# A change to a kernel

A Trainium2 kernel in raw Bass. Each change is traced through the code before it is run; then its result is given, and at the end why.

## The inputs

From the reference program:

~~~python
D_MODEL = 1024
BATCH = 1
SEQ = 2048
DEPTH = 2
DEC_BATCH = 8
DEC_SEQ = 4
PAST_LEN = 2048
PAGE_SIZE = 128
A_HEADS = 8
A_KV_HEADS = 2
A_GROUP = A_HEADS // A_KV_HEADS
A_HEAD_DIM = 64
WINDOW = 128
A_ROT_DIM = A_HEAD_DIM // 4
ROPE_THETA_A = 500000.0
B_HEADS = 4
B_DK = 128
B_DV = 128
RET_CHUNK = 128
ROPE_THETA_B = 10000.0
EPS = 1e-6
A_WIDTH = A_HEADS * A_HEAD_DIM
A_KV_WIDTH = A_KV_HEADS * A_HEAD_DIM
B_QK_WIDTH = B_HEADS * B_DK
B_V_WIDTH = B_HEADS * B_DV
MIX_WIDTH = A_WIDTH + B_V_WIDTH
SPLITS = (A_WIDTH, A_KV_WIDTH, A_KV_WIDTH, A_WIDTH, B_QK_WIDTH, B_QK_WIDTH, B_V_WIDTH, B_V_WIDTH)
IN_WIDTH = A_WIDTH + 2 * A_KV_WIDTH + A_WIDTH + 2 * B_QK_WIDTH + 2 * B_V_WIDTH
kernel_name = 'hymba_swa_sink_retention_step'
_drawn_inputs = setup_inputs
def setup_inputs(seed: int = 0) -> dict:
    key = jax.random.key(seed)
    ks = jax.random.split(key, 11)
    w_buf = min(WINDOW, PAST_LEN)
    f32 = jnp.float32
    return {
        'x_prompt': jax.random.normal(ks[0], (BATCH, SEQ, D_MODEL), f32),
        'x_sample': jax.random.normal(ks[1], (DEC_BATCH, DEC_SEQ, D_MODEL), f32),
        'cache_swa_k': jax.random.normal(ks[2], (DEPTH, DEC_BATCH, w_buf, A_KV_HEADS, A_HEAD_DIM), f32),
        'cache_swa_v': jax.random.normal(ks[3], (DEPTH, DEC_BATCH, w_buf, A_KV_HEADS, A_HEAD_DIM), f32),
        'state_ret': 0.5 * jax.random.normal(ks[4], (DEPTH, DEC_BATCH, B_HEADS, B_DK, B_DV), f32),
        'w_in': jax.random.normal(ks[5], (DEPTH, D_MODEL, IN_WIDTH), f32) * (D_MODEL ** -0.5),
        'w_out': jax.random.normal(ks[6], (DEPTH, MIX_WIDTH, D_MODEL), f32) * (MIX_WIDTH ** -0.5),
        'norm_g': 1.0 + 0.02 * jax.random.normal(ks[7], (DEPTH, D_MODEL), f32),
        'q_norm_g': 1.0 + 0.02 * jax.random.normal(ks[8], (DEPTH, A_HEAD_DIM), f32),
        'k_norm_g': 1.0 + 0.02 * jax.random.normal(ks[9], (DEPTH, A_HEAD_DIM), f32),
        'sinks': 0.5 * jax.random.normal(ks[10], (DEPTH, A_HEADS), f32),
    }
def setup_inputs(seed=0):
    import zlib
    import numpy as np
    out = dict(_drawn_inputs(seed))
    spreads = {}
    factors = {'q_norm_g': 8.0, 'sinks': 47.389}
    for name, (base, spread) in spreads.items():
        noise = np.random.default_rng([zlib.crc32(name.encode()), seed]).standard_normal(out[name].shape)
        drawn = base * np.exp(spread * noise) if base else spread * noise
        out[name] = jnp.asarray(drawn.astype(out[name].dtype))
    for name, factor in factors.items():
        out[name] = (out[name] * factor).astype(out[name].dtype)
    return out
~~~

## The kernel

This version passes the check below. Parts that the changes do not touch are left out, as marked.

~~~python
import concourse.bass as bass
from concourse import mybir
from contextlib import ExitStack
F32 = mybir.dt.float32
F16 = mybir.dt.float16
BF16 = mybir.dt.bfloat16
I32 = mybir.dt.int32
U16 = mybir.dt.uint16
ALU = mybir.AluOpType
ACT = mybir.ActivationFunctionType
AX = mybir.AxisListType
D_MODEL, SEQ, DEPTH, DEC_BATCH, DEC_SEQ, PAST = 1024, 2048, 2, 8, 4, 2048
# ... lines 13 to 20 left out
STEPS = TILES + 1
NS = DEC_BATCH * DEC_SEQ
ROWS = SEQ + NS
A_W, KV_W, B_W = A_HEADS * A_DIM, A_KV * A_DIM, B_HEADS * DK
# ... lines 25 to 106 left out
        self.sample = self.fixed and c == at
        self.first = self.fixed and c == (1 if at == 0 else 0)
# ... lines 109 to 111 left out
        self.c, self.i, self.at = c, i, at
# ... lines 113 to 118 left out
CV0 = 7
def mid(c, i=0):
    return Step(c, i, SAMPLE_AT)
# ... lines 122 to 130 left out
def early(c, i=0):
# ... lines 132 to 134 left out
def trunk(nc, x_prompt, x_sample, cache_k, cache_v, state_ret, w_in, w_out, norm_g, q_g, k_g, sinks,
          rope_ap, rope_as, rope_bp, rope_bs, mask_a, mask_s, decay, decay_s, cols, ident,
          y_p, y_s, nk_p, nv_p, nst_p, nk_s, nv_s, nst_s, mixed):
    with ExitStack() as ctx:
# ... lines 139 to 169 left out
        mq, mqq, minv, mdd = sb("mq", [P, 1]), sb("mqq", [P, 2]), sb("minv", [P, 2]), sb("mdd", [P, 2])
        xss, xms, xy, xt = (sb(n, [P, m]) for n, m in (("xss", 2), ("xms", 2), ("xy", 4), ("xt", 2)))
        ck = r1[:, 0:1024].rearrange("p (b c) -> p b c", c=KV_W)
        cv = r1[:, 1024:2048].rearrange("p (b c) -> p b c", c=KV_W)
# ... lines 174 to 209 left out
        pe_piece, act_piece, dve_piece = sem("pe_piece"), sem("act_piece"), sem("dve_piece")
# ... lines 211 to 213 left out
        a_qk, a_tk, a_te = sem("a_qk_ready"), sem("a_transposed"), sem("a_transposes_out")
# ... lines 215 to 225 left out
        ckv_ld, sts_ld = sem("cache_loaded"), sem("sample_state_loaded")
        mx_ld, x_ld = (sem("mixed_loaded0"), sem("mixed_loaded1")), (sem("x_loaded0"), sem("x_loaded1"))
        y_out = (sem("y_out0"), sem("y_out1"))
        o_sc, o_ms, o_tm, o_hi, o_lo = (sem(n) for n in (
            "o_scale", "o_scaled", "o_transposed", "o_hi", "o_lo"))
        h_sq, h_rs, h_xn, h_t, h_hi, h_lo = (sem(n) for n in (
# ... lines 232 to 236 left out
        ch_ou, ch_p, ch_h = sem("chain_o_unscale"), sem("chain_prologue"), sem("chain_h")
# ... lines 238 to 268 left out
        def piece(ph, L, s, p):
            if s.sample:
                return L * PIECES + PIECE0[ph] + 2 * s.at
            n = 3 if ph == "A" else 2
            if s.fixed and s.c < s.at:
                return L * PIECES + PIECE0[ph] + s.c * n + p
            return L * PIECES + PIECE0[ph] + 1 - n + s.v * n + p
# ... lines 276 to 295 left out
        def wparts(L, kind, k=KT, c=0):
# ... lines 297 to 328 left out
        def _(pe):
            def proj(ph, L, s, p, k0, k1):
# ... lines 331 to 333 left out
                if k0 == 0:
                    pe.wait_ge(dve_piece, j)
                    if ph == "O" and p == 0:
                        pe.wait_ge(o_lo, L * STEPS + s.v + 1)
                    if ph == "A" and p == 0:
                        pe.wait_ge(h_lo, L * STEPS + s.v + 1)
                for k in range(k0, k1):
                    for part, wpart in ((0, 0), (0, 1), (1, 0)):
                        if ph == "O":
# ... lines 343 to 351 left out
            def proj_sample(ph, L):
                s = Step(0) if ph == "A" else mid(SAMPLE_AT)
                j0 = piece(ph, L, s, 0)
                pe.wait_ge(dve_piece, j0 + 1 if ph == "A" else j0)
                if ph == "O":
                    pe.wait_ge(o_lo, L * STEPS + s.v + 1)
                if ph == "A":
                    pe.wait_ge(h_lo, L * STEPS + SAMPLE_AT + 1)
                for k in range(KT):
                    for part, wpart in ((0, 0), (0, 1), (1, 0)):
                        lhs = mT[s.par][:, k, part, 0:NS] if ph == "O" else hT[:, part, k, SEQ:SEQ + NS]
# ... lines 363 to 372 left out
            def a_T(L, s):
                if s.sample:
                    pe.wait_ge(a_qk, an(L, s) + 1)
                    alone(pe, ckv_ld, (L + 1) * 32)
                    pe.wait_ge(h_lo, (L + 1) * STEPS)
# ... lines 378 to 386 left out
                else:
                    if s.first:
                        pe.wait_ge(a_po, 2 * an(L, s))
                    pe.wait_ge(a_qk, an(L, s) + 1)
                    if not s.first:
# ... lines 392 to 397 left out
            def cached_keys(g):
                for q in range(DEC_BATCH):
                    last = nc.tensor.transpose(XX[q // 4][0:A_DIM, (q % 4) * P:(q % 4 + 1) * P],
                                               ck[:, q, g * A_DIM:(g + 1) * A_DIM], eye[:, :])
                return last
            def a_S(L, s, g):
# ... lines 404 to 429 left out
            def a_PT(L, s, g):
                if s.sample and g == 0:
                    pe.wait_ge(s_ce, L + 1)
                pe.wait_ge(a_ex, 2 * an(L, s) + g + 1)
                for q in range(8):
                    last = nc.tensor.transpose(XX[q // 4][:, (q % 4) * P:(q % 4 + 1) * P],
                                               prob[:, q * P:(q + 1) * P], eye[:, :])
                if s.sample:
                    last = nc.tensor.transpose(TK[0:NS, P:2 * P], prob[:, KEYS:KEYS + NS], eye[:, :])
                last.then_inc(a_pt, 1)
            def a_PV(L, s, g):
                n = an(L, s)
                if s.sample:
                    pe.wait_ge(a_po, 2 * n + g + 1)
                else:
                    pe.wait_ge(a_pl, 2 * tn(L, s) + g + 1)
                if not (s.sample and g == 0):
                    pe.wait_ge(a_mx, 2 * n + g)
                if s.sample:
                    for q in range(DEC_BATCH):
                        nc.tensor.matmul(OB[:, 0:A_DIM], pT[:, q * P:(q + 1) * P],
                                         cv[:, q, g * A_DIM:(g + 1) * A_DIM], start=(q == 0), stop=False)
                    o = A_W + KV_W + g * A_DIM
                    last = nc.tensor.matmul(OB[:, 0:A_DIM], pT[0:NS, KEYS:KEYS + P],
                                            land[0:NS, 0, o:o + A_DIM], start=False, stop=True)
                else:
                    for h in range(A_GROUP):
                        for q in range(2):
                            o = (h * 2 + q) * P
                            for e, ve in ((0, 0), (0, 1), (1, 0)):
                                last = nc.tensor.matmul(OB[:, h * A_DIM:(h + 1) * A_DIM], pT16[:, e, o:o + P],
                                                        v16[:, q, ve, h // 2 * A_DIM:(h // 2 + 1) * A_DIM],
                                                        start=(q == 0 and e == ve), stop=(q == 1 and e == 1))
                last.then_inc(a_pv, 1)
# ... lines 464 to 470 left out
            def b_ST(ph, L, s):
                r = s.rows
                if s.fixed and s.c == s.at + 1:
                    pe.wait_ge(b_su, bn(ph, L, s))
                pe.wait_ge(b_te, bn(ph, L, s) + 1)
                for h in range(2):
                    last = nc.tensor.matmul(S0[0:r, h * r:(h + 1) * r], qkT[:, (2 + h) * r:(3 + h) * r],
                                            qkT[:, h * r:(h + 1) * r], start=True, stop=True)
                last.then_inc(b_st, 1)
            def b_OS(ph, L, s):
# ... lines 481 to 483 left out
                if ph == "B0" and s.first:
# ... lines 485 to 491 left out
                for h in range(2):
                    v = land[0:r, b, 512 + h * P:512 + (h + 1) * P]
                    nc.tensor.matmul(OB[0:r, h * P:(h + 1) * P], stm[0:r, h * r:(h + 1) * r], v,
                                     start=True, stop=s.first)
# ... lines 496 to 499 left out
                    elif not s.first:
# ... lines 501 to 517 left out
            def o_Tm(L, s):
                if s.fixed and s.c == SAMPLE_AT + 1:
                    pe.wait_ge(o_lo, L * STEPS + s.v)
                alone(pe, o_ms, L * STEPS + s.v + 1)
                tr8(msc, m_banks(s), s.rows).then_inc(o_tm, 1)
            def h_T(L, s):
                n = hn(L, s)
                if not pro(L):
                    pe.wait_ge(h_lo, n)
                elif not (s.fixed and s.c < 2):
                    pe.wait_ge(h_lo, s.v - 1)
                alone(pe, h_xn, n + 1)
                tr8(xn_of(L, s), h_banks(L, s), s.rows).then_inc(h_t, 1)
            def step2(ph, L, s, f):
                for p in range(2):
                    for half in range(2):
                        proj(ph, L, s, p, half * KT // 2, (half + 1) * KT // 2)
                        for work in f[2 * p + half]:
                            work()
# ... lines 537 to 547 left out
                proj("A", L, s, 2, 3 * q, KT)
            def a_work(L, s, old=True):
                late = old and not (s - 2).sample
                def f0():
                    if old:
# ... lines 553 to 567 stand in the diff
                    a_S(L, s - 1, 1)
                return [f0, f1, f2, f3]
            def b_work(ph, L, s):
                return [[lambda: b_T(ph, L, s - 1)], [lambda: b_ST(ph, L, s - 1)],
                        [lambda: b_OS(ph, L, s - 1)], []]
# ... lines 573 to 579 left out
            def layer(L, last):
                E, F = Step(STEPS - 1), mid(STEPS - 1)
                T0, T1, S, T2 = (mid(c) for c in range(4))
                if not last:
                    pe.wait_ge(h_lo, (L + 1) * STEPS)
# ... lines 585 to 593 left out
                pe.wait_ge(w_lo, wparts(L, "B0"))
                step2("B0", L, T0, [
                    [lambda: a_PV(L, E - 1, 0), lambda: a_T(L, E), lambda: a_PT(L, E - 1, 1)],
                    [lambda: a_PV(L, E - 1, 1), lambda: a_S(L, E, 0)],
                    [],
# ... lines 599 to 606 stand in the diff
                        pe.wait_ge(w_lo, wparts(L, "B1"))
                        step2("B1", L, T0, b_work("B0", L, F + 1))
                        step2("B1", L, T1, b_work("B1", L, T1))
                    proj_sample(ph, L)
                    b_T(ph, L, T1)
                    step2(ph, L, T2, [
                        [lambda: b_ST(ph, L, T1)],
                        [lambda: b_OS(ph, L, T1), lambda: b_T(ph, L, S)],
                        [lambda: b_ST(ph, L, S)],
                        [lambda: b_OS(ph, L, S)]])
                    step2(ph, L, mid(4), b_work(ph, L, mid(4)))
                    with pe.Fori(0, (STEPS - 5) // 2 - hb(ph)) as i:
                        for c in (5, 6):
                            step2(ph, L, mid(c, i), b_work(ph, L, mid(c, i)))
                step2("B1", L, F - 1, b_work("B1", L, F - 1))
                step2("B1", L, F, [
                    [lambda: b_T("B1", L, F - 1)],
                    [lambda: b_ST("B1", L, F - 1), lambda: o_Tm(L, T0)],
                    [lambda: b_OS("B1", L, F - 1)],
                    [lambda: b_T("B1", L, F)]])
                pe.wait_ge(w_lo, wparts(L, "O"))
                step2("O", L, T0, [
                    [lambda: b_ST("B1", L, F), lambda: o_Tm(L, T1)],
                    [lambda: b_OS("B1", L, F)], [], []])
                def o_h(s):
                    return [] if last else [lambda: h_T(L, s)]
                def o_work(s):
# ... lines 634 to 641 stand in the diff
                step2("O", L, F - 1, o_work(F - 1))
                step2("O", L, F, o_work(F))
            with pe.Fori(0, DEPTH - 1) as L:
                layer(L, False)
            layer(DEPTH - 1, True)
        @block.vector
        def _(v):
# ... lines 649 to 664 left out
            def w_top(L, kind):
                n = 2 * wn(L, kind)
                v.wait_ge(ch_wm, n + 1)
                V.tensor_tensor(w_mx[:, :], w_mx[:, :], ones[:, :] if kind == "O" else g_cur[:, :],
# ... lines 669 to 676 left out
            def w_scale(L, kind):
# ... lines 678 to 681 left out
                V.tensor_scalar(w_gs[:, :], ones[:, :] if kind == "O" else g_cur[:, :], w_s[:, 0:1], None,
                                ALU.mult).then_inc(w_sc, 1)
                c = cs[kind]
                ch(V.tensor_scalar(c[:, 0:1], w_q[:, :], 1.0 if kind == "O" else 1.0 / H_SCALE, None, ALU.mult))
# ... lines 686 to 695 left out
            def w_gain(layer):
                src = g_all[:, layer, :] if isinstance(layer, int) else \
                    g_all[:, bass.ds(layer, 1), :].rearrange("p o k -> p (o k)")
                return V.tensor_copy(g_cur[:, :], src)
            def a_land_q(L, s):
# ... lines 701 to 707 left out
                if not s.sample:
                    last.then_inc(dve_piece, 1)
                V.tensor_reduce(ss[0:r, 0:8], sq[0:r, 0:A_W].rearrange("p (h d) -> p h d", d=A_DIM),
                                AX.X, ALU.add)
            def a_land_k(L, s):
# ... lines 713 to 721 left out
                if not s.sample:
                    last.then_inc(dve_piece, 1)
# ... lines 724 to 729 left out
            def a_rotate(L, s, ch):
# ... lines 731 to 733 left out
                tab = t_ras[0:r, :, :] if s.sample else (
                    t_rap[:, s.tile, :, :] if s.fixed else
                    t_rap[:, bass.ds(s.tile, 1), :, :].rearrange("p o c d -> p (o c) d"))
# ... lines 737 to 746 left out
                V.tensor_tensor(xb, rp1[0:r, :, 1, :], rp2[0:r, :, 0, :], ALU.add).then_inc(a_qk, 1)
# ... lines 748 to 754 left out
            def gate(ph, L, s, p, n, col):
# ... lines 756 to 762 left out
                V.scalar_tensor_tensor(out=th, in0=th, scalar=1.0, in1=src,
                                       op0=ALU.add, op1=ALU.mult).then_inc(dve_piece, 1)
# ... lines 765 to 783 left out
            def a_softmax(L, s, g):
# ... lines 785 to 799 left out
                else:
                    m = t_ma[:, 2 if s.first else s.par, :].bitcast(BF16)
# ... lines 802 to 845 left out
            def b_rope(ph, L, s):
                r, b = s.rows, lpar(ph, s)
                v.wait_ge(pe_piece, piece(ph, L, s, 0) + 1)
                tab = t_rbs[0:r, :, :] if s.sample else (
                    t_rbp[:, s.tile, :, :] if s.fixed else
                    t_rbp[:, bass.ds(s.tile, 1), :, :].rearrange("p o c d -> p (o c) d"))
# ... lines 852 to 862 left out
                else:
# ... lines 864 to 869 left out
                    last.then_inc(dve_piece, 1)
                    v.wait_ge(dve_piece, piece(ph, L, s, 0) + 2)
# ... lines 872 to 931 left out
            def o_scale(L, s):
                r, b = s.rows, s.par
                ch = Chain(v, ch_om, 2, L * STEPS + s.v)
                v.wait_ge(mx_ld[b], 16 * (L * (9 - b) + s.half + 1))
                ch(V.tensor_reduce(mq[0:r, :], mxt[0:r, b, :], AX.X, ALU.max, apply_absolute_value=True))
                ch(V.tensor_scalar(mqq[0:r, b:b + 1], mq[0:r, :], TOP, TINY, ALU.mult, ALU.max))
                V.reciprocal(minv[0:r, b:b + 1], mqq[0:r, b:b + 1]).then_inc(o_sc, 1)
                ch.end()
            def o_unscale(L, s):
                r, b = s.rows, s.par
                ch = Chain(v, ch_ou, 1, L * STEPS + s.v)
                ch(V.tensor_scalar(mdd[0:r, b:b + 1], mqq[0:r, b:b + 1], cs["O"][0:r, 0:1], None, ALU.mult))
                ch.end()
            def lo(ready, n, banks, r, dst):
                for q, bk in enumerate(banks):
                    v.wait_ge(ready, n + q + 1)
                    src = bk[:, :].rearrange("p (k t) -> p k t", t=P)[:, :, 0:r]
                    last = V.tensor_tensor(dst(1, q), src, dst(0, q), ALU.subtract)
                return last
            def o_mlo(L, s):
                m = mT[s.par]
                lo(o_hi, 2 * (L * STEPS + s.v), m_banks(s), s.rows,
                   lambda e, q: m[:, 4 * q:4 * q + 4, e, 0:s.rows]).then_inc(o_lo, 1)
            def h_lo_part(L, s):
                lo(h_hi, 2 * hn(L, s), h_banks(L, s), s.rows,
                   lambda e, q: hT[:, e, 4 * q:4 * q + 4, hcols(s)]).then_inc(h_lo, 1)
            def o_add(L, s, p):
                r, b = s.rows, s.par
                v.wait_ge(pe_piece, piece("O", L, s, p) + 1)
                if p == 0:
                    v.wait_ge(x_ld[b], 16 * (L * (9 - b) + s.half + 1))
                if s.sample:
                    for j in range(2 * p, 2 * p + 2):
                        x = xt_[0:r, b, j * 256:(j + 1) * 256]
                        last = V.scalar_tensor_tensor(out=x, in0=quarter("O", j)[:, 0:256], scalar=mdd[0:r, b:b + 1],
                                                      in1=x, op0=ALU.mult, op1=ALU.add)
                    if p == 1:
                        last.then_inc(dve_piece, 1)
                    return
                x = xt_[0:r, b, p * 512:(p + 1) * 512]
                V.scalar_tensor_tensor(out=x, in0=bank("O", s, p)[0:r, :], scalar=mdd[0:r, b:b + 1], in1=x,
                                       op0=ALU.mult, op1=ALU.add).then_inc(dve_piece, 1)
            def h_rstd(L, s):
                r, b = s.rows, s.par
                ch = Chain(v, ch_h, 1 + RSQRT_LINKS, L * STEPS + s.v)
                v.wait_ge(h_sq, hn(L, s) + 1)
                ch(V.tensor_scalar(xms[0:r, 0:1], xss[0:r, 0:1], 1.0 / D_MODEL, EPS, ALU.mult, ALU.add))
                y = xy[0:r, b:b + 1]
                rsqrt(ch, xms[0:r, 0:1], y, xt[0:r, 0:1])
                V.tensor_scalar(y, y, H_SCALE, None, ALU.mult).then_inc(h_rs, 1)
                ch.end()
# ... lines 983 to 991 left out
            E = Step(STEPS - 1)
            v.sem_inc(dve_piece, 1)
# ... lines 994 to 1004 left out
            for j in range(1, PAIRS + 1):
# ... lines 1006 to 1009 left out
                h_lo_part(-1, Step(2 * j - 2))
                h_lo_part(-1, Step(2 * j - 1))
# ... lines 1012 to 1020 left out
            h_lo_part(-1, E)
            v.wait_ge(c_ld, CONST_LOADS * 16)
            def layer(L, last):
                v.wait_ge(qk_ld, 32 * (L + 1))
                by_batch = sk_all[:, bass.ds(L, 1), :].rearrange("p o (g b h) -> p (o b) g h", g=A_KV, h=2)
# ... lines 1026 to 1028 left out
                V.tensor_copy(sks[:, :], sks_all[:, bass.ds(L, 1), :].rearrange("p o k -> p (o k)"))
                V.tensor_scalar(nsks[:, :], sks_all[:, bass.ds(L, 1), :].rearrange("p o k -> p (o k)"), -1.0,
# ... lines 1031 to 1066 left out
                for c in range(CV0):
# ... lines 1068 to 1075 left out
                with v.Fori(0, KT // 2) as i:
                    for c in (0, 1):
                        a_step(Step(CV0 + c, i), c + 2 * i)
                for c in range(CV0 + KT, STEPS):
                    a_step(Step(c))
                T0, T1, S, T2 = (mid(c) for c in range(4))
                F = mid(STEPS - 1)
                a_lo(L, E)
                a_plo(L, E - 1, 1)
                a_mix(L, E - 1, 1)
                a_vcopy(L, E)
                a_softmax(L, E, 0)
                V.memset(r1[:, 2048:2048 + 2 * 288], 0.0)
                b_rope("B0", L, T0)
                a_plo(L, E, 0)
                a_softmax(L, E, 1)
                gate("B0", L, T0, 1, 256, 768)
                a_mix(L, E, 0)
                b_rope("B0", L, T1)
                a_plo(L, E, 1)
                b_decay("B0", L, T0)
                a_mix(L, E, 1)
                gate("B0", L, T1, 1, 256, 768)
                b_state("B0", L, T0)
                b_mix("B0", L, T0)
                def b_step(ph, s, k=None):
                    nxt = "B1" if ph == "B0" else "O"
# ... lines 1103 to 1111 left out
                for ph, nxt in (("B0", "B1"), ("B1", "O")):
                    if ph == "B1":
                        b_decay("B0", L, F)
                        b_rope("B1", L, T0)
                        b_state("B0", L, F)
                        b_mix("B0", L, F)
                        gate("B1", L, T0, 1, 256, 768)
                        b_step("B1", T1)
                    b_rope(ph, L, S)
                    gate(ph, L, S, 1, 256, 768)
                    b_decay(ph, L, T1)
                    b_vbd(ph, L, S)
                    b_state(ph, L, T1)
                    b_mix(ph, L, T1)
                    b_decay(ph, L, S)
                    b_rope(ph, L, T2)
                    gate(ph, L, T2, 1, 256, 768)
                    for q in range(4):
                        w_absmax(L, nxt, q)
                    b_state(ph, L, S)
                    b_mix(ph, L, S)
                    for c in range(4, CV0):
                        b_step(ph, mid(c))
# ... lines 1135 to 1141 left out
                    with v.Fori(0, KT // 2) as i:
                        for c in (0, 1):
                            b_step(ph, mid(CV0 + c, i), c + 2 * i)
# ... lines 1145 to 1147 left out
                for s in (T0, T1):
                    o_scale(L, s)
                    o_unscale(L, s)
                b_decay("B1", L, F - 1)
                b_rope("B1", L, F)
                o_mlo(L, T0)
# ... lines 1154 to 1167 stand in the diff
                        v.wait_ge(dve_piece, piece("O", L, s - 1, 1) + 2)
                        o_unscale(L, s + 1)
                        o_mlo(L, s + 1)
                    if k is not None:
                        w_low(L + 1, "A", k, 0)
                    if not (s.fixed and s.c >= STEPS - 2):
                        o_scale(L, s + 2)
                    o_add(L, s, 0)
                    if k is not None:
                        w_low(L + 1, "A", k, 1)
                    if not last:
                        h_lo_part(L, s - 1)
                    o_add(L, s, 1)
                    if k is not None:
                        w_low(L + 1, "A", k, 2)
                o_step(T1)
                v.wait_ge(dve_piece, piece("O", L, T1, 1) + 2)
                o_unscale(L, T2)
                o_mlo(L, T2)
                if not last:
                    h_rstd(L, T1)
# ... lines 1189 to 1200 stand in the diff
                    if not last and c == 5:
                        w_top(L + 1, "A")
                    if not last and c == 6:
                        w_scale(L + 1, "A")
                with v.Fori(0, KT // 2) as i:
                    for c in (0, 1):
                        o_step(mid(CV0 + c, i), None if last else c + 2 * i)
                o_step(F - 1)
                o_step(F)
                if not last:
                    h_rstd(L, F)
                    h_lo_part(L, F)
# ... lines 1213 to 1216 left out
        def _(act):
            A = nc.scalar
            def w_high(L, kind, k, c):
                act.wait_ge(w_sc, wn(L, kind) + 1)
                done = wparts(L, kind, k, c)
                if not isinstance(done, int) or done > 0:
                    act.wait_ge(w_lo, done)
                A.activation(w16(kind, k, c, 0), raw(kind, k, c), ACT.Copy,
                             scale=w_gs[:, run(k, 1)]).then_inc(w_hi, 1)
# ... lines 1226 to 1231 stand in the diff
                r, b, c = s.rows, s.par, cs["A"]
                act.wait_ge(pe_piece, piece("A", L, s, 1) + 1)
                if s.fixed and s.c == 2:
                    act.wait_ge(kvs_out, (L + 1) * 256)
# ... lines 1236 to 1242 left out
            def a_tanh(L, s):
                r = s.rows
                act.wait_ge(pe_piece, piece("A", L, s, 2) + 1)
                src, c = (quarter("A", 2), cs["A"][2 * NS:3 * NS, :]) if s.sample else (bank("A", s, 2), cs["A"])
                A.activation(land[0:r, s.par, A_W + 2 * KV_W:], src[0:r, :], ACT.Tanh,
# ... lines 1248 to 1253 stand in the diff
                                 TK[0:A_DIM, A_HEADS * NS:(A_HEADS + A_KV) * NS], ACT.Copy)
                    last = cached_keys_out()
                else:
                    A.activation(kT_hi[:, s.par, :], S0[:, 0:P], ACT.Copy, scale=qk_s[:, 1:2])
                    A.activation(qT16[:, 0, :], TK[:, :], ACT.Copy, scale=qk_s[:, 0:1]).then_inc(qk_hi, 1)
                    return
                last.then_inc(a_te, 1)
# ... lines 1261 to 1287 left out
            def b_vg(ph, L, s):
                r, b, c = s.rows, lpar(ph, s), cs[ph]
                act.wait_ge(pe_piece, piece(ph, L, s, 1) + 1)
# ... lines 1291 to 1326 left out
            def o_mscale(L, s):
                r, b, n = s.rows, s.par, L * STEPS + s.v
                act.wait_ge(o_sc, n + 1)
                if not s.sample:
                    act.wait_ge(o_tm, n)
                A.activation(msc[0:r, :], mxt[0:r, b, :], ACT.Copy, scale=minv[0:r, b:b + 1]).then_inc(o_ms, 1)
            def hi(banks, r, dst, ready):
                for q, bk in enumerate(banks):
                    src = bk[:, :].rearrange("p (k t) -> p k t", t=P)[:, :, 0:r]
                    A.activation(dst(q), src, ACT.Copy).then_inc(ready, 1)
            def o_mhi(L, s):
                act.wait_ge(o_tm, L * STEPS + s.v + 1)
                m = mT[s.par]
                hi(m_banks(s), s.rows, lambda q: m[:, 4 * q:4 * q + 4, 0, 0:s.rows], o_hi)
            def h_squares(L, s):
                r = s.rows
                if pro(L):
                    act.wait_ge(x4_ld[s.ring], 16 * (s.turn + 1))
                    x, out, col = x4[0:r, s.ring, :], xsq, 0 if s.par or s.sample else 1
                    if not s.sample:
                        act.wait_ge(h_sq, s.v)
                else:
                    act.wait_ge(dve_piece, piece("O", L, s, 1) + 2)
                    x, out, col = xt_[0:r, s.par, :], xn, 0
                    act.wait_ge(h_t, hn(L, s))
                A.activation(out[0:r, :], x, ACT.Square, accum_out=xss[0:r, col:col + 1]).then_inc(h_sq, 1)
            def h_norm(L, s):
                r, col = s.rows, s.par
                x = xt_[0:r, s.par, :]
                if pro(L):
                    x, col = x4[0:r, s.ring, :], 0 if s.sample else (2, 3, 0, 1)[(s.c - 1) % 4]
                    if not (s.fixed and s.c < 2):
                        act.wait_ge(h_t, s.v - 1)
                act.wait_ge(h_rs, hn(L, s) + 1)
                A.activation(xn_of(L, s)[0:r, :], x, ACT.Copy, scale=xy[0:r, col:col + 1]).then_inc(h_xn, 1)
            def h_hi_part(L, s):
                act.wait_ge(h_t, hn(L, s) + 1)
                hi(h_banks(L, s), s.rows, lambda q: hT[:, 0, 4 * q:4 * q + 4, hcols(s)], h_hi)
            E = Step(STEPS - 1)
            act.wait_ge(init, 1)
            h_squares(-1, early(0))
            h_norm(-1, early(0))
            h_squares(-1, early(1))
            h_squares(-1, early(2))
            for j in range(1, TILES // 2 + 1):
                h_norm(-1, early(2 * j - 1))
                if j < TILES // 2:
                    h_squares(-1, early(2 * j + 1))
                    h_squares(-1, early(2 * j + 2))
                h_hi_part(-1, early(2 * j - 2))
                h_norm(-1, early(2 * j))
                h_hi_part(-1, early(2 * j - 1))
# ... lines 1379 to 1381 left out
                            w_high(0, "A", q, c)
            h_hi_part(-1, E)
            def layer(L, last):
                def a_step(s, k=None):
                    tail, old = not s.sample, not (s.fixed and s.c < 2)
# ... lines 1387 to 1397 stand in the diff
                    if tail:
                        a_exp(L, s - 1, 0)
                        if (s - 1).sample:
                            act.wait_ge(s_ct, L + 1)
                            cached_keys_out().then_inc(s_ce, 1)
# ... lines 1403 to 1405 left out
                    if tail:
                        a_exp(L, s - 1, 1)
                    a_tanh(L, s)
                for c in range(CV0):
                    a_step(Step(c))
                with act.Fori(0, KT // 2) as i:
                    for c in (0, 1):
                        a_step(Step(CV0 + c, i), c + 2 * i)
                for c in range(CV0 + KT, STEPS):
                    a_step(Step(c))
                a_tout(L, E)
                a_pout(L, E - 1, 1)
                a_exp(L, E, 0)
                a_pout(L, E, 0)
                T0, T1, S, T2 = (mid(c) for c in range(4))
                F = mid(STEPS - 1)
                b_vg("B0", L, T0)
                a_exp(L, E, 1)
                b_tout("B0", L, T0)
                a_pout(L, E, 1)
                b_vg("B0", L, T1)
                b_squares("B0", L, T0)
                def b_step(ph, s, k=None):
                    nxt = "B1" if ph == "B0" else "O"
# ... lines 1430 to 1436 left out
                for ph in ("B0", "B1"):
                    if ph == "B1":
                        b_tout("B0", L, F)
                        b_squares("B0", L, F)
                        b_vg("B1", L, T0)
                        b_step("B1", T1)
                    act.wait_ge(b_mx, bn(ph, L, T0) + 1)
                    b_vg(ph, L, S)
                    b_tout(ph, L, T1)
                    b_squares(ph, L, T1)
                    b_tout(ph, L, S)
                    act.wait_ge(b_mx, bn(ph, L, T1) + 1)
                    b_vg(ph, L, T2)
                    b_squares(ph, L, S)
                    for c in range(4, CV0):
                        b_step(ph, mid(c))
                    with act.Fori(0, KT // 2) as i:
                        for c in (0, 1):
                            b_step(ph, mid(CV0 + c, i), c + 2 * i)
# ... lines 1456 to 1458 left out
                o_mscale(L, T0)
                b_tout("B1", L, F - 1)
                o_mhi(L, T0)
                o_mscale(L, T1)
# ... lines 1463 to 1466 left out
                o_mhi(L, T1)
                o_mscale(L, S)
                if not last:
                    act.wait_ge(st_out, (L + 1) * 64 + 64)
                def o_step(s, k=None):
                    if not last:
                        h_squares(L, s - 1)
                    if not (s.fixed and s.c == STEPS - 1):
                        o_mhi(L, s + 1)
                    if k is not None:
                        w_high(L + 1, "A", k, 0)
                    if not last:
                        h_norm(L, s - 1)
                    if not (s.fixed and s.c >= STEPS - 2):
                        o_mscale(L, s + 2)
                    if k is not None:
                        w_high(L + 1, "A", k, 1)
                    if not last:
                        h_hi_part(L, s - 1)
                    if k is not None:
                        w_high(L + 1, "A", k, 2)
                o_step(T1)
                o_mhi(L, T2)
                if not last:
# ... lines 1491 to 1499 stand in the diff
                        o_step(mid(CV0 + c, i), None if last else c + 2 * i)
                o_step(F - 1)
                o_step(F)
                if not last:
                    h_squares(L, F)
                    h_norm(L, F)
                    h_hi_part(L, F)
# ... lines 1507 to 1510 left out
        def _(pool):
            G = nc.gpsimd
            def share_max(L, kind):
                alone(pool, w_max, wn(L, kind) + 1)
                G.partition_all_reduce(w_am[:, :], w_m1[:, :], P, bass.bass_isa.ReduceOp.max).then_inc(w_all, 1)
# ... lines 1516 to 1520 left out
            def layer(L, last):
                for kind, after in (("B0", "A"), ("B1", "B0"), ("O", "B1"), ("A", "O"))[:3 if last else 4]:
                    nl = L + 1 if kind == "A" else L
                    pool.wait_ge(dve_piece, L * PIECES + PIECE0[after] + 1)
# ... lines 1525 to 1530 left out
        def _(sp):
            def xs(s, prompt, sample):
                return sample if s.sample else (
                    prompt[s.col:s.col + P, :] if s.fixed else prompt[bass.ds(s.col, P), :])
            def load_x(L, s, prompt, sample):
                sp.dma_start(xt_[0:s.rows, s.par, :], xs(s, prompt, sample)).then_inc(x_ld[s.par], 16)
            def mixed_rows(s):
                return slice(s.col, s.col + s.rows) if s.fixed else bass.ds(s.col, P)
# ... lines 1539 to 1547 left out
            def load_mixed(L, s):
                p = s.par
                if s.fixed and s.c <= SAMPLE_AT:
                    for c in (1, 2):
                        sp.wait_ge(mix_out[c % 2], 16 * mix_count("B1", L, mid(c)) + 16)
                else:
                    sp.wait_ge(mix_out[p], 16 * mix_count("B1", L, s) + 16)
                    sp.wait_ge(mix_out[1 - p], 16 * (L * MIX_OUT[1 - p] + MIX_OUT0["B1"][1 - p]) + 16)
                sp.dma_start(mxt[0:s.rows, p, :], mixed[mixed_rows(s), :]).then_inc(mx_ld[p], 16)
            def load_states(ph, L):
                for h in range(2):
                    src = state_ret[bass.ds(L, 1), :, 2 * hb(ph) + h, :, :].rearrange("o b k v -> k (o b) v")
# ... lines 1560 to 1564 left out
            def load_gains(layer):
                one = slice(layer, layer + 1) if isinstance(layer, int) else bass.ds(layer, 1)
# ... lines 1567 to 1572 left out
            for c in range(4):
                load_early(early(c))
# ... lines 1575 to 1577 left out
            for c in range(4, 8):
                next_early(early(c))
# ... lines 1580 to 1589 left out
            with nc.allow_non_contiguous_dma(reason="small gains and sinks"):
                load_gains(0)
                each = -(-len(loads) // (STEPS - 8))
                for c in range(8, STEPS):
                    next_early(early(c))
                    for dst, src in loads[(c - 8) * each:(c - 7) * each]:
                        sp.dma_start(dst, src).then_inc(c_ld, 16)
            sp.dma_start(ys, xp).then_inc(xy_cp, 16)
            sp.dma_start(ysm, xsm).then_inc(xy_cp, 16)
            for o, i in ((nk_s, cache_k), (nv_s, cache_v)):
# ... lines 1600 to 1612 stand in the diff
                        sp.dma_start(o[bass.ds(L, 1), q, WINDOW - DEC_SEQ:WINDOW].rearrange("o w g d -> (o w) (g d)"),
                                     land[q * DEC_SEQ:(q + 1) * DEC_SEQ, 0, c0:c0 + KV_W]).then_inc(kvs_out, 16)
                store_mix("A", L, Step(0))
                load_states("B0", L)
                store_mix("A", L, Step(1))
# ... lines 1618 to 1620 left out
                        store_mix("A", L, Step(c, i))
                for o, c0 in ((nk_p, A_W), (nv_p, A_W + KV_W)):
                    sp.dma_start(at(o).rearrange("o n w g d -> (o n w) (g d)"),
                                 land[:, E.par, c0:c0 + KV_W]).then_inc(kv_out, 16)
                if not last:
# ... lines 1626 to 1631 stand in the diff
                    for h in range(2):
                        sp.wait_ge(b_su, bn(ph, L, S) + 1)
                        dst = at(nst_s)[:, :, 2 * hb(ph) + h, :, :].rearrange("o b k v -> k (o b) v")
                        sp.dma_start(dst, stS[:, h, :, :]).then_inc(sts_out, 16)
                    store_mix(ph, L, S)
# ... lines 1637 to 1639 left out
                    else:
                        load_mixed(L, T0)
                        load_mixed(L, T1)
                        sp.wait_ge(xy_cp, 32)
                        load_x(L, T0, ys, ysm)
# ... lines 1645 to 1650 stand in the diff
                        load_x(L, T1, ys, ysm)
                    sp.wait_ge(b_su, bn(ph, L, F) + 1)
                    for h in range(2):
# ... lines 1654 to 1662 stand in the diff
                    sp.wait_ge(dve_piece, piece("O", L, s, 1) + 2)
                    sp.dma_start(xs(s, ys, ysm), xt_[0:s.rows, s.par, :]).then_inc(y_out[s.par], 16)
                    if loads:
                        alone(sp, y_out[s.par], 16 * (L * (9 - s.par) + s.half + 1))
# ... lines 1667 to 1673 stand in the diff
                    for c in (3, 4):
# ... lines 1675 to 1680 stand in the diff
                alone(sp, y_out[1], 16 * (L + 1) * 8)
            with sp.Fori(0, DEPTH - 1) as L:
                layer(L, False)
            layer(DEPTH - 1, True)
# ... lines 1685 to 1689 left out
            for p in range(2):
                sp.wait_ge(y_out[p], 16 * DEPTH * (9 - p))
# ... lines 1692 to 1719 left out
~~~

## The check

Each version is built for the chip and then run in the instruction-level simulator with its race detector on. The run must end, and the outputs must be finite and agree with the reference within bounds. A version can fail by a data race, a semaphore race, a deadlock, NaN or inf, wrong values, a read of memory that it has not written, or a refusal by the build. The simulator fills memory that was never written with NaN and refuses most reads of bytes that still belong to an earlier tile. The race detector takes semaphore waits and drains, with what follows from them, as order. Queue order serves between TensorE's matmuls and transposes, except in the row-tile case below; on another engine it does not order a compute instruction's write after an earlier compute instruction's read, whatever the distance. It also counts as data races, when nothing orders them, two engines on one PSUM bank and 32-partition quadrant, reads included; two matmuls from different row tiles of one tiling mode into one bank and quadrant; and two Pool instructions in which different Q7 cores both read or both write the same 16 partitions, the cores being counted from each operand's start partition. A wait on an engine's compute instruction covers its earlier compute instructions. Most reads of SBUF or PSUM bytes last written under another tensor's name are refused, padding included.

## Change 1, to the kernel above

~~~diff
--- before.py
+++ after.py
@@ -553,15 +553,20 @@
                         a_PV(L, s - 2, 0)
                     if old and not late:
                         a_PT(L, s - 2, 1)
-                    a_T(L, s - 1)
+                    if not (s - 1).sample:
+                        a_T(L, s - 1)
                     if late:
                         a_PT(L, s - 2, 1)
                 def f1():
-                    a_S(L, s - 1, 0)
+                    if (s - 1).sample:
+                        a_T(L, s - 1)
+                    else:
+                        a_S(L, s - 1, 0)
                 def f2():
                     if old:
                         a_PV(L, s - 2, 1)
                     if (s - 1).sample:
+                        a_S(L, s - 1, 0)
                         cached_keys(1).then_inc(s_ct, 1)
                 def f3():
                     a_PT(L, s - 1, 0)
@@ -599,8 +604,8 @@
                     [lambda: a_PT(L, E, 0), lambda: a_S(L, E, 1)]])
                 step2("B0", L, T1, [
                     [lambda: a_PV(L, E, 0), lambda: b_T("B0", L, T0)],
-                    [lambda: a_PT(L, E, 1), lambda: b_ST("B0", L, T0)],
-                    [lambda: a_PV(L, E, 1)],
+                    [lambda: a_PT(L, E, 1)],
+                    [lambda: b_ST("B0", L, T0), lambda: a_PV(L, E, 1)],
                     [lambda: b_OS("B0", L, T0)]])
                 for ph in ("B0", "B1"):
                     if ph == "B1":
@@ -634,8 +639,8 @@
                     return [[] if s.fixed and s.c == STEPS - 1 else [lambda: o_Tm(L, s + 1)], [], o_h(s - 1), []]
                 step2("O", L, T1, [[lambda: o_Tm(L, S)], [], o_h(T0), [lambda: o_Tm(L, T2)]])
                 proj_sample("O", L)
-                step2("O", L, T2, [[lambda: o_Tm(L, mid(4))], o_h(T1), o_h(S), []])
-                step2("O", L, mid(4), o_work(mid(4)))
+                step2("O", L, T2, [[lambda: o_Tm(L, mid(4))], o_h(T1), [], []])
+                step2("O", L, mid(4), [[lambda: o_Tm(L, mid(5))] + o_h(S), [], o_h(T2), []])
                 with pe.Fori(0, (STEPS - 7) // 2) as i:
                     for c in (5, 6):
                         step2("O", L, mid(c, i), o_work(mid(c, i)))
@@ -1154,14 +1159,16 @@
                 b_state("B1", L, F - 1)
                 b_mix("B1", L, F - 1)
                 gate("B1", L, F, 1, 256, 768)
+                o_scale(L, S)
                 b_decay("B1", L, F)
                 o_add(L, T0, 0)
                 b_state("B1", L, F)
                 o_mlo(L, T1)
                 b_mix("B1", L, F)
                 o_add(L, T0, 1)
-                o_scale(L, S)
-                def o_step(s, k=None):
+                def o_step(s, k=None, early=False):
+                    if early and not last:
+                        h_lo_part(L, s - 2)
                     if not last:
                         h_rstd(L, s - 1)
                     if not (s.fixed and s.c == STEPS - 1):
@@ -1189,12 +1196,21 @@
                 o_scale(L, mid(4))
                 o_add(L, S, 0)
                 o_add(L, S, 1)
+                v.wait_ge(dve_piece, piece("O", L, S, 1) + 2)
+                o_unscale(L, mid(4))
+                o_mlo(L, mid(4))
                 if not last:
                     h_lo_part(L, T1)
+                    h_rstd(L, S)
+                o_scale(L, mid(5))
+                o_add(L, T2, 0)
+                o_add(L, T2, 1)
+                if not last:
                     w_gain(L + 1).then_inc(ch_l, 1)
                     v.wait_ge(ch_l, L * 2 + 3)
                 for c in range(3, CV0):
-                    o_step(mid(c))
+                    if c > 3:
+                        o_step(mid(c), early=c == 4)
                     if not last and c < 6:
                         for q in ((0, 1), (2, 3, 4), (5, 6, 7))[c - 3]:
                             w_absmax(L + 1, "A", q)
@@ -1226,6 +1242,8 @@
             def a_q(L, s):
                 r = s.rows
                 act.wait_ge(pe_piece, piece("A", L, s, 0) + 1)
+                if s.first:
+                    act.wait_ge(a_qk, L * STEPS + 1)
                 A.activation(sq[0:r, 0:A_W], bank("A", s, 0)[0:r, :], ACT.Square,
                              scale=cs["A"][0:r, 0:1]).then_inc(act_piece, 1)
             def a_kv(L, s):
@@ -1248,6 +1266,9 @@
                              scale=c[0:r, 1:2]).then_inc(act_piece, 1)
             def a_tout(L, s):
                 act.wait_ge(a_tk, an(L, s) + 1)
+                if s.sample and isinstance(L, int):
+                    for p in range(2):
+                        act.wait_ge(y_out[p], 16 * L * (9 - p))
                 if s.sample:
                     A.activation(qT[0:A_DIM, 0:A_HEADS * NS], TK[0:A_DIM, 0:A_HEADS * NS], ACT.Copy)
                     A.activation(knew[0:A_DIM, :, :].rearrange("p g n -> p (g n)"),
@@ -1387,11 +1408,13 @@
                     late = old and not (s - 2).sample
                     if old and not late:
                         a_pout(L, s - 2, 1)
-                    if tail:
+                    if tail and not (s - 1).sample:
                         a_tout(L, s - 1)
                     if late:
                         a_pout(L, s - 2, 1)
                     a_q(L, s)
+                    if tail and (s - 1).sample:
+                        a_tout(L, s - 1)
                     if k is not None:
                         w_high(L, "B0", k, 0)
                     a_kv(L, s)
@@ -1491,9 +1514,21 @@
                     h_squares(L, T1)
                     h_norm(L, T1)
                 o_mscale(L, mid(4))
+                o_mhi(L, mid(4))
                 if not last:
                     h_hi_part(L, T1)
-                for c in range(3, CV0):
+                    h_squares(L, S)
+                    h_norm(L, S)
+                o_mscale(L, mid(5))
+                o_mhi(L, mid(5))
+                if not last:
+                    h_hi_part(L, S)
+                    h_squares(L, T2)
+                    h_norm(L, T2)
+                o_mscale(L, mid(6))
+                if not last:
+                    h_hi_part(L, T2)
+                for c in range(5, CV0):
                     o_step(mid(c))
                 with act.Fori(0, KT // 2) as i:
                     for c in (0, 1):
@@ -1600,13 +1635,15 @@
                 for l in range(DEPTH):
                     sp.dma_start(o[l, :, 0:WINDOW - DEC_SEQ].rearrange("b w g d -> b (w g d)"),
                                  i[l, :, DEC_SEQ:WINDOW].rearrange("b w g d -> b (w g d)")).then_inc(kc_out, 16)
+            def load_caches(L):
+                for dst, src in ((ck, cache_k), (cv, cache_v)):
+                    sp.dma_start(dst, src[bass.ds(L, 1)].rearrange("o b w g d -> w (o b) (g d)")).then_inc(ckv_ld, 16)
+            sp.wait_ge(h_lo, STEPS)
+            load_caches(0)
             E = Step(STEPS - 1)
             def layer(L, last):
                 def at(x):
                     return x[bass.ds(L, 1)]
-                sp.wait_ge(h_lo, (L + 1) * STEPS)
-                for dst, src in ((ck, cache_k), (cv, cache_v)):
-                    sp.dma_start(dst, at(src).rearrange("o b w g d -> w (o b) (g d)")).then_inc(ckv_ld, 16)
                 sp.wait_ge(a_qk, L * STEPS + 1)
                 for o, c0 in ((nk_s, A_W), (nv_s, A_W + KV_W)):
                     for q in range(DEC_BATCH):
@@ -1626,6 +1663,9 @@
                     load_gains(L + 1)
                 T0, T1, S, T2 = (mid(c) for c in range(4))
                 F = mid(STEPS - 1)
+                def next_mixed(s):
+                    sp.wait_ge(o_ms, L * STEPS + s.v + 1)
+                    load_mixed(L, s + 2)
                 for ph in ("B0", "B1"):
                     store_mix(ph, L, T0)
                     store_mix(ph, L, T1)
@@ -1645,6 +1685,8 @@
                     with sp.Fori(0, (STEPS - 5) // 2) as i:
                         for c in (3, 4):
                             store_mix(ph, L, mid(c, i))
+                    if ph == "B1":
+                        next_mixed(T0)
                     store_mix(ph, L, F - 1)
                     if ph == "B1":
                         sp.wait_ge(b_qk, (L + 1) * 2 * STEPS)
@@ -1654,9 +1696,6 @@
                         sp.dma_start(at(nst_p)[:, 0, 2 * hb(ph) + h, :, :].rearrange("o k v -> (o k) v"),
                                      state[:, h * P:(h + 1) * P]).then_inc(st_out, 16)
                     store_mix(ph, L, F)
-                def next_mixed(s):
-                    sp.wait_ge(o_ms, L * STEPS + s.v + 1)
-                    load_mixed(L, s + 2)
                 def o_step(s, loads=True, mixed_loads=True):
                     if mixed_loads:
                         next_mixed(s + 1)
@@ -1667,7 +1706,6 @@
                         if not last:
                             sp.wait_ge(h_xn, hn(L, s) + 1)
                         load_x(L, s + 2, ys, ysm)
-                next_mixed(T0)
                 for c in range(3):
                     o_step(mid(c))
                 with sp.Fori(0, (STEPS - 7) // 2) as i:
@@ -1675,6 +1713,9 @@
                         o_step(mid(c, i))
                 o_step(F - 3)
                 o_step(F - 2, mixed_loads=False)
+                if not last:
+                    sp.wait_ge(o_ms, (L + 1) * STEPS)
+                    load_caches(L + 1)
                 o_step(F - 1, False, False)
                 o_step(F, False, False)
                 alone(sp, y_out[0], 16 * (L + 1) * 9)
~~~

### Trace

1. Hunks in diff order.
 - PE `a_work`: the sample's `a_T` moves from f0 to f1, and its `a_S(…,0)` from f1 to f2 (TK, XX, `ck`).
 - PE B0/T1: `b_ST` moves one slot later (S0).
 - PE O: `h_T(S)` leaves T2's slots for step 4's first slot, behind `o_Tm(5)`.
 - DVE: `o_scale(S)` is earlier; T2's O step is unrolled; `h_lo_part(S)` moves into `o_step(4, early)`.
 - ACT: `a_q` waits `a_qk` for `s.first`; the sample's `a_tout` waits `y_out` and follows `a_q`.
 - ACT O: steps 3 and 4 are unrolled.
 - SP: cache loads are hoisted to before layer 0 and into the tail of layer L; `next_mixed(T0)` moves into B1.

2. Is `sq` overwritten early? `a_tout(sample)` used to precede `a_q(first)`, and through `a_tk` it ordered the DVE's read of `sq` for the sample. The new `act.wait_ge(a_qk, L * STEPS + 1)` stands before the `sq` write. `a_rotate` increments `a_qk` after `a_land_q`'s `tensor_reduce`, and a wait covers earlier work of that engine. The read is closed.

3. Can the A reorder hang? The slots come after 6, 12, 16 and 22 k-tiles, so f1 falls inside piece 1 and f2 between piece 1 and piece 2. Step 1 has j = 1, 2, 3. Piece 2 needs `dve_piece` 3, which is the first step's q landing. That needs `a_q(first)`, which needs the sample's `a_qk`, with no need of `a_T`. ACT then reaches `a_tout`, which waits for f1's `a_T`; PE's f2 `a_S` comes after that. The dependency of `a_q(first)` on the sample's `a_qk` already held through `a_tk`. No cycle appears.

4. `cached_keys(1)` writes XX right after `a_S(sample,0)`. The former code also had only projection matmuls between the two on PE, so no wait is lost there. The body of `a_S` is left out.

5. What does `a_land_q(first)` newly overlap? It is now free of `a_tout(sample)`. It lands in parity 1, while the sample's rows sit in `land[..., 0, ...]`, as the `nk_s` stores show. Its remaining operands are left out; nothing printed makes them meet `qT` or `knew`.

6. `b_ST(T0)` in slot 2: B0's `a_PV(E,1)` needs `a_plo(E,1)`, which on DVE follows `b_rope("B0",T1)`, needing only T1's piece 0. Piece 0 ends before slot 1. `b_ST` needs `b_tout(T0)`, which on ACT follows `a_exp(E,1)`. Neither waits on slot 2.

7. `o_scale(S)` early writes `minv[:,0]`, which `o_mscale(T0)` reads on ACT. It first waits `mx_ld[0]` for S, and SP issues that load after `o_ms` of T0. `mdd[:,0]` is untouched by `o_scale`, and `o_unscale(T0)` precedes it on DVE. The same wait protects `mxt[:,0]`. SP reaches `next_mixed(T0)` after storing steps 3 to 14. ACT places `o_mscale(T0)` just before `b_tout("B1",F-1)`, and DVE has `o_scale(T0)` before that point and `o_scale(S)` after `b_mix(F-1)`. The stores that SP still owes, F-1 and F, are not needed by the load. The `mix_out` values that `load_mixed(S)` waits for were already met for T0.

8. The O sequence, lists checked against each other.
 - DVE: after `o_step(T1)` come `o_mlo(T2)`, `h_rstd(T1)`, `o_scale(4)`, `o_add(S)`, `o_mlo(4)`, `h_lo(T1)`, `h_rstd(S)`, `o_scale(5)`, `o_add(T2)`, then `o_step(4)`: `h_lo(S)`, `h_rstd(T2)`, `o_mlo(5)`, `o_scale(6)`, `o_add(4,0)`, `h_lo(T2)`.
 - ACT: `o_mscale(4)`, `o_mhi(4)`, `h_hi(T1)`, `h_squares/h_norm(S)`, `o_mscale(5)`, `o_mhi(5)`, `h_hi(S)`, `h_squares/h_norm(T2)`, `o_mscale(6)`, `h_hi(T2)`, then steps 5 and 6.
 - Each step appears once on both, and the chain bases `s.v` keep rising.

9. Is there a hang in that sequence? T2's pieces are 5 and 6, step 4's are 7 and 8. T2's second piece needs `dve_piece` 6, given by `o_add(S)` (piece 4). That precedes `o_mlo(4)`, whose `o_hi` comes from `o_Tm(4)` in T2's first slot. `h_T(T1)` follows, so `h_lo(T1)` can run. Step 4's piece 7 needs 7, given by `o_add(T2,0)`. `o_Tm(5)` needs `o_ms(5)`, ACT's next item after `h_norm(S)`; then `h_T(S)` finds `h_xn(S)` done. `o_mhi(5)` and `h_hi(S)` follow, and `h_T(T2)` in slot 2 needs `h_lo(S)`, the first item of `o_step(4)`. `o_scale(6)` needs SP's `load_mixed(6)`, gated by `o_ms(4)` and `h_xn(S)`, both earlier. The order is acyclic.

10. Buffers of that sequence. `o_mhi(4)` writes `mT[0]`, which `proj_sample("O")` reads; its `o_tm` wait comes from a transpose behind those matmuls. `o_mhi(5)` over `mT[1]` is likewise behind T2's projection. `o_unscale(4)` over `mdd[:,0]` follows the wait `piece("O",S,1)+2`, that is 6. `xn` and `xss` for S wait `h_t` of T1. `h_T(S)` shares a slot with `o_Tm(5)`; `m_banks` and `h_banks` are left out, though the former steps also had transposes of both kinds pending without a wait between.

11. Cache load hoist. SP waits `o_ms` at `(L+1)*STEPS` before writing `r1[:, 0:2048]`. All 17 `o_mscale` are then complete, hence every `mxt` read, since each `o_mscale` follows its `o_scale`. The former wait also covered `h_lo` and `y_out`. Does `xt_` or `msc` share those bytes? The allocations are left out. The new `y_out` wait in `a_tout` restores the order for `qT`, `knew` and the cached keys against pending stores of `xt_`, counts 144 and 128 at L = 1. At L = 0 the count is 0, so nothing is waited for there. The sample's own layer-1 writes before it, of `sq` and `land`, had no `y_out` order before either.

12. Does SP stall there? `o_mscale(F)` runs in ACT's `o_step(F-2)`. It needs `mixed` of F, loaded by SP's `o_step(F-3)`. Nothing in it needs the later `o_step(F-1)`. `ckv_ld` counts 32 for layer 0; the next 32 begin only after layer 0's O phase, when PE's wait for 32 has long passed. The last layer skips the load.

13. Weighing: the riskiest access is the early write of `ck` and `cv` under the tail of O. The line that closes it on the printed code is `sp.wait_ge(o_ms, (L + 1) * STEPS)`, with the `y_out` waits serving the rest. Every moved wait found a successor and no cycle turned up. The remaining doubt is the unseen layout of `r1` and the banks. The forecast is a pass.

Verdict before the run: it passes the check (chance of passing: 75 in 100).

### Result

The version passed the check. It also gave the right result on a Trainium2 chip.

## Why change 1 passed

A near version failed with a data race:

~~~text
RaceCondition: Single-core race (core 0)
WRITE(mdd) without proper synchronization with prior op READ(mdd) which is DVE instruction #2405, but this WRITE is only synchronized with DVE instructions through #2400.
Prior Instruction I-10737 : DVE TensorScalarPtr out=[dt.float32@r1_set+2816:[[4096, 32], [1, 256]]] in=[dt.float32@PB_set+49152:[[512, 32], [1, 256]], dt.float32@mdd_set:[[2, 32], [1, 1]], dt.float32@r1_set+2816:[[4096, 32], [1, 256]]] op0=AluOpType.mult reverse0=False op1=AluOpType.add reverse1=False apply_transpose=False is_tensor_scalar_addr=False is_scalar_tensor_tensor=True is_tensor_tensor_scan=False negate_second_output=False  update:S[dve_piece]++1
[cut]
~~~

From that version to this one:

~~~diff
--- before.py
+++ after.py
@@ -1197,4 +1197,5 @@
                 o_add(L, S, 0)
                 o_add(L, S, 1)
+                v.wait_ge(dve_piece, piece("O", L, S, 1) + 2)
                 o_unscale(L, mid(4))
                 o_mlo(L, mid(4))
@@ -1266,4 +1267,7 @@
             def a_tout(L, s):
                 act.wait_ge(a_tk, an(L, s) + 1)
+                if s.sample and isinstance(L, int):
+                    for p in range(2):
+                        act.wait_ge(y_out[p], 16 * L * (9 - p))
                 if s.sample:
                     A.activation(qT[0:A_DIM, 0:A_HEADS * NS], TK[0:A_DIM, 0:A_HEADS * NS], ACT.Copy)
~~~

The easiest place to break was the unrolled T2 step on the Vector engine. `o_add(L, S, 1)` reads `mdd[0:r, b:b + 1]` as its scalar, with b = 0. `o_unscale(L, mid(4))` then overwrites the same column, since step 4 also has parity 0.

In the kernel before the change, `o_step(mid(3))` held `v.wait_ge(dve_piece, piece("O", L, s - 1, 1) + 2)` ahead of that overwrite. The unrolled code keeps it as `v.wait_ge(dve_piece, piece("O", L, S, 1) + 2)`. The count is `L * PIECES + PIECE0["O"] + 6`, which only the last instruction of `o_add(S, 1)` reaches. A wait on it covers the earlier ones.

The near version lacks this line. Its message names I-10737, DVE #2405, a 32-partition read of `mdd_set` that increments `dve_piece`: the last `o_add` of the sample. The later write was ordered only through #2400. The message does not print the writer, but `o_unscale` is the only printed writer of `mdd`, and the race is gone once the wait stands right before `o_unscale(L, mid(4))`. The other added wait, in ACT's `a_tout`, orders no access to `mdd`.

The deciding rule is the check's: outside TensorE, queue order does not order a compute instruction's write after an earlier compute instruction's read. The Trainium skill's Vector page measures same-engine read-after-write only, so harm on a chip from the near version is not run.

The trace in hindsight. The forecast was right. Step 10 decided it: "`o_unscale(4)` over `mdd[:,0]` follows the wait", and its 6, counted from `L * PIECES + PIECE0["O"]`, recounts. Step 12 is false in one detail: the next cache load does not begin "only after layer 0's O phase", since `load_caches(L + 1)` stands before `o_step(F - 1, False, False)` and waits only for the last `o_mscale`; PE's wait for 32 has still long passed by then. Step 3's argument uses only f1 and f2, whose places are in left-out lines. Step 13 ranked the `ck`/`cv` load as riskiest; the near run failed on `mdd`.

Steps 4, 5, 10 (the banks) and 11 rest on left-out lines; step 10's bank remark leaned on what former steps did. Step 11's doubt about `xt_` is likely settled by the message: `r1_set+2816` equals 2048 + 3 * 256 in elements, and the row is 4096, so `xt_` starts after `ck` and `cv`, which end at 2048. For `msc` and the bank layout, the pass shows only that the checker found no race.

To carry over. When a looped step is unrolled by hand on the Vector engine, check that each wait the step body held before overwriting a per-parity scalar is restated, because queue order does not count there for a write after a read.
